# A change to a kernel

A Trainium2 kernel in raw Bass. Each change is traced through the code before it is run; then its result is given, and at the end why.

## The inputs

From the reference program:

~~~python
D_MODEL = 2048
BATCH = 1
SEQ = 256
DEPTH = 1
GRID_W = 64
CTX_LEN = 256
MIX_WIDTH = D_MODEL
DA_HEADS = 8
DA_QK_DIM = 64
DA_V_DIM = 2 * DA_QK_DIM
DA_WIDTH = DA_HEADS * DA_V_DIM
NA_HEADS = 8
NA_HEAD_DIM = 128
NA_WIDTH = NA_HEADS * NA_HEAD_DIM
NA_WIN_ROWS = 8
NA_WIN_COLS = 16
Q_BLOCK = 128
ROPE_BASE = 10000.0
NORM_EPS = 1e-6
SUBLN_EPS = 1e-5
IN_COLS = 4 * DA_WIDTH + 4 * NA_WIDTH
NA_OFF = 4 * DA_WIDTH
CHUNK = 64
D_MIX = D_MODEL
D_CONV = D_MIX // 2
D_MLSTM = D_MIX - D_CONV
CONV_K = 3
M_HEADS = 8
M_HEAD_DIM = D_MLSTM // M_HEADS
D_IN = 3 * D_CONV + 4 * D_MLSTM + 2 * M_HEADS
PEER_HEADS = 8
N_KEYS = 128
N_EXPERTS = N_KEYS * N_KEYS
PEER_TOPK = 16
PEER_QDIM = 256
PEER_HALF = PEER_QDIM // 2
PEER_BLOCK = 128
ALPHA = (2 * DEPTH) ** 0.25
BETA = (8 * DEPTH) ** -0.25
LN_EPS = 1e-5
_drawn_inputs = setup_inputs
def setup_inputs(seed=0):
    out = dict(first_inputs(seed))
    for name, value in second_inputs(seed + 1).items():
        if name != "x":
            out[name + "_2"] = value
    return out
def setup_inputs(seed=0):
    import zlib
    import numpy as np
    out = dict(_drawn_inputs(seed))
    spreads = {}
    factors = {'norm_g': 8.0,
     'b_mod': 3.572,
     'lam_q1': 8.0,
     'lam_k1': 8.0,
     'lam_q2': 3.851,
     'lam_k2': 8.0,
     'subln_g': 8.0,
     'rpb': 8.0,
     'ln_in_b_2': 4.67,
     'conv_b_2': 8.0,
     'mh_norm_g_2': 5.159,
     'ln1_b_2': 5.065,
     'ln2_b_2': 5.616}
    for name, (base, spread) in spreads.items():
        noise = np.random.default_rng([zlib.crc32(name.encode()), seed]).standard_normal(out[name].shape)
        drawn = base * np.exp(spread * noise) if base else spread * noise
        out[name] = __import__('jax').numpy.asarray(drawn.astype(out[name].dtype))
    for name, factor in factors.items():
        out[name] = (out[name] * factor).astype(out[name].dtype)
    return out
~~~

## The kernel

This version passes the check below. Parts that the changes do not touch are left out, as marked.

~~~python
import concourse.bass as bass
from concourse import mybir
from contextlib import ExitStack, contextmanager
T = 256
D = 2048
P = 128
KT = D // P
TT = T // P
WA = 1024
HEADS = 8
SLAB = 1024
LAMBDA_INIT = 0.2
# ... lines 13 to 17 left out
NRAW = 4
C_IDENT, C_ONES, C_TRI, C_IOTA = 0, 128, 256, 384
# ... lines 20 to 26 left out
def peer_block_kernel(nc, io):
# ... lines 28 to 51 left out
    with ctx:
        def keep(name, shape, dt=F):
            return ctx.enter_context(nc.sbuf_tensor(name, shape, dt))
        raw = keep("raw", [P, NRAW, SLAB])
# ... lines 56 to 66 left out
        def pairs(eng, before, body, items=2 * HEADS):
# ... lines 68 to 83 left out
        def load_slabs(sp, src, base, first, last):
            def one(reg, off):
# ... lines 86 to 89 left out
                sp.dma_start(raw[:, off % NRAW, :], src(src_at)).then_inc(raw_ready[off % NRAW], 16)
# ... lines 91 to 97 left out
        def round_slab(act, reg, m):
            raw_wait(act, (reg, m))
            for x, half in enumerate(HALVES):
                act.wait_ge(multiplied, halves(reg, m) + (x + 1))
                act.activation(w_hi[m % 2][:, half], raw[:, m % NRAW, half], ACT.Copy).then_inc(hi_ready, 1)
        def split_slab(dve, reg, m):
            for x, half in enumerate(HALVES):
                dve.wait_ge(hi_ready, halves(reg, m) + (x + 1))
                dve.tensor_tensor(w_lo[m % 2][:, half], raw[:, m % NRAW, half], w_hi[m % 2][:, half].bitcast(F),
# ... lines 107 to 133 left out
        PS = ctx.enter_context(nc.psum_tensor("PS", [P, 8, 512], F))
        cst = keep("cst", [P, C_KEEP])
        ident = cst[:, C_IDENT:C_IDENT + P]
# ... lines 137 to 177 left out
        def transpose_z(pe, src, b, z_tr, from_act, from_dve):
            if b >= 4:
                pe.wait_ge(from_dve if b % 2 else from_act, b // 2 - 1)
            for k in range(2):
                for t in range(TT):
                    last = pe.transpose(PS[:, BANKS[b % 4], (2 * k + t) * P:(2 * k + t + 1) * P],
                                        src[:, t, (2 * b + k) * P:(2 * b + k + 1) * P], ident)
# ... lines 185 to 220 left out
        def head_act(act, y, g, x_hi, m, z_tr, from_act, from_dve, head_hi, parted):
            def hi(b):
                act.wait_ge(from_dve if b % 2 else from_act, b // 2 + 1)
                act.activation(x_hi[:, 2 * b:2 * b + 2, :], y[:, b % 4, :, :], ACT.Copy).then_inc(head_hi, 1)
# ... lines 225 to 261 left out
                        c = slice(k * 512, (k + 1) * 512)
                        last = mm3(pe, outs[t], (x_hi[:, kk, tok], x_lo[:, kk, tok]), (w_hi[n % 2][:, c], w_lo[n % 2][:, c]),
                                   False, kk == KT - 1)
                        if t:
                            last.then_inc(multiplied, 1)
                if t == 0:
                    last.then_inc(first_tile, 1)
        def scale_of(dve, step, t):
            step(dve.reciprocal(mv[:, t, 4:5], mv[:, t, 3:4]))
            return dve.scalar_tensor_tensor(mv[:, t, 6:7], mv[:, t, 0:1], -1.0, mv[:, t, 4:5], ALU.mult, ALU.mult)
        def z_act(act, to, t, cols):
            act.activation(to[:, t, cols], h_buf[:, t, cols], ACT.Identity, bias=mv[:, t, 6:7], scale=mv[:, t, 4:5])
        def z_dve(dve, to, t, cols):
            dve.tensor_scalar(to[:, t, cols], h_buf[:, t, cols], mv[:, t, 4:5], mv[:, t, 6:7], ALU.mult, ALU.add)
        def finish_piece(dve, hz, n, par, par_in, made):
            x, t, c = n // 8, n // 4 % 2, n % 4
            if n == 0:
                dve.wait_ge(par_in[0], par_in[1])
            if n == 8:
                dve.wait_ge(made, 8)
            piece = hz[:, t, c * 512:(c + 1) * 512]
            dve.tensor_tensor(piece, piece, par[x][:, c * 512:(c + 1) * 512], (ALU.mult, ALU.add)[x]).then_inc(made, 1)
        h_buf = nc.alloc_sbuf_tensor_at("h_buf", [P, TT, D], F, offset=H_OFFSET)
        stats = keep("stats", [P, TT, 4, 6])
        mv = keep("mv", [P, TT, 8])
        lnc = keep("lnc", [P, 4, KT])
        with ExitStack() as first:
            def buf(name, shape, dt=F, where=first):
                return where.enter_context(nc.sbuf_tensor(name, shape, dt))
            csta = buf("csta", [P, C_ALL - C_KEEP])
            perm = csta[:, C_PERM - C_KEEP:C_PERM - C_KEEP + P]
            cos_t = csta[:, C_COS - C_KEEP:C_COS - C_KEEP + T]
            sin_t = csta[:, C_SIN - C_KEEP:C_SIN - C_KEEP + T]
            na_mask = csta[:, C_NAMASK - C_KEEP:C_NAMASK - C_KEEP + 64]
            gateT = buf("gateT", [P, KT])
            csilu = buf("csilu", [P, KT, 2])
            cc = nc.alloc_sbuf_tensor_at("cc", [P, KT, 2, P // 2], F, offset=H_OFFSET)
            bm = buf("bm", [P, 48 + KT])
            lam = buf("lam", [P, 8])
            o_a = buf("o_a", [P, TT, WA])
            o_b = buf("o_b", [P, TT, WA])
            ss = buf("ss", [P, 3, HEADS, TT])
            sub_g = buf("sub_g", [P, P])
            late = first.enter_context(ExitStack())
            x_at = nc.sbuf_base
            x_hi = buf("x_hi", [P, KT, 2 * T], R, late)
            x_lo = buf("x_lo", [P, KT, 2 * T], R, late)
            with ExitStack() as ph:
                xs = buf("xs", [P, 4, D], F, ph)
                xT = buf("xT", [P, KT, 2 * T], F, ph)
                junk = xT[:, 4:8, :].rearrange("p a b -> p (a b)")
                cin = buf("cin", [P, KT, 2], F, ph)
                cex = buf("cex", [P, KT, 2], F, ph)
                lamv = buf("lamv", [P, 4, 64], F, ph)
                lamp = buf("lamp", [P, 2, 64], F, ph)
                ms = buf("ms", [P, 4, 4], F, ph)
                mk = buf("mk", [P, KT, 2, 2], F, ph)
                ab = buf("ab", [P, KT, 2], F, ph)
                c_hi = buf("c_hi", [P, KT, 2], R, ph)
                c_lo = buf("c_lo", [P, KT, 2], R, ph)
                pick2 = buf("pick2", [P, 2], F, ph)
                srow = buf("srow", [P, 512], F, ph)
                c_rows = nc.alloc_sbuf_tensor_at("c_rows", [P, KT, 4, P // 4], R, offset=H_OFFSET + KT * P * 4)
                x_in = [sem(f"x_in{i}") for i in range(4)]
                c_in = sem("c_in")
                exp_c, silu_c, rows_c, sq, rms_asked, rms_given, normed, tr, tr_out, tr_outv, lam_asked, lam_given = (
                    sem(n) for n in ("exp_c", "silu_c", "rows_c", "sq", "rms_asked", "rms_given", "normed", "tr", "tr_out", "tr_outv",
                                     "lam_asked", "lam_given"))
                shift_hi, shift_lo, shift_mm, shift_row, shift_tr, shifted, scale_mm, scaled, affine, x_round = (
                    sem(n) for n in ("shift_hi", "shift_lo", "shift_mm", "shift_row", "shift_tr", "shifted", "scale_mm", "scaled",
                                     "affine", "x_round"))
                N_EACH = N_MOD // 2
                def shift_place(i):
                    return i if i < 8 else 8 + 2 * (i - 8) + 1
                def scale_place(i):
                    return 8 + 2 * i if i < N_EACH - 8 else N_EACH + i
                def place_free(sp, n):
                    for i in range(N_EACH):
                        if shift_place(i) == n:
                            sp.wait_ge(shift_lo, 2 * i + 2)
# ... lines 342 to 347 stand in the diff
                    @blk.sync
                    def _(sp):
                        sp.dma_start(cin[:, :, :], io["c_cols"]).then_inc(c_in, 16)
                        for n in range(N_MOD):
                            if n >= NRAW:
                                place_free(sp, n - NRAW)
                            sp.dma_start(raw[:, n % NRAW, :], src_mod(n)).then_inc(raw_ready[n % NRAW], 16)
                        for n in range(NRAW):
                            place_free(sp, N_MOD - NRAW + n)
                            sp.dma_start(raw[:, n, :], src_a(n)).then_inc(raw_ready[n], 16)
                    @blk.gpsimd
                    def _(pool):
                        clear_last_stage(pool)
                        small_load(pool, cst[:, :], io["consts"][:, 0:C_KEEP])
                        small_load(pool, csta[:, :], io["consts"][:, C_KEEP:C_ALL])
                        small_load(pool, bm[:, :], io["mod_cols"])
                        small_load(pool, lamv[:, :, :].rearrange("p a b -> p (a b)"), bcast(io["lam_in"]))
                        with loop(pool, KT - 2) as k:
                            pool.wait_ge(x_round, k + 1)
                            pool.tensor_tensor(x_lo[:, k, :], xT[:, k, :], x_hi[:, k, :].bitcast(F), ALU.subtract)
                    @blk.scalar
                    def _(act):
                        for t in range(4):
                            act.dma_start(xs[:, t, :], io["x" if t < 2 else "ctx"][(t % 2) * P:(t % 2 + 1) * P, :])\
                               .then_inc(x_in[t], 16)
                        act.wait_ge(c_in, 16)
                        act.activation(cex[:, :, :], cin[:, :, :], ACT.Exp, scale=-1.0).then_inc(exp_c, 1)
                        act.sem_inc(hi_ready, 2 * N_MOD)
                        def square(t):
                            act.wait_ge(x_in[t], 16)
                            if t:
                                act.wait_ge(sq, t)
                            act.activation(junk[:, :], xs[:, t, :], ACT.Square, accum_out=ms[:, t, 0:1]).then_inc(sq, 1)
                        def shift_round(i):
                            m = shift_place(i)
                            raw_wait(act, (None, m))
                            for x, half in enumerate(HALVES):
                                if i >= 2:
                                    act.wait_ge(shift_mm, 2 * (i - 2) + x + 1)
                                act.activation(w_hi[i % 2][:, half], raw[:, m % NRAW, half], ACT.Copy).then_inc(shift_hi, 1)
                        def rounded(k):
                            act.wait_ge(affine, k + 1)
                            act.activation(x_hi[:, k, :], xT[:, k, :], ACT.Copy).then_inc(x_round, 1)
                        square(0)
                        for i in range(8):
                            shift_round(i)
                            if i in (1, 3, 5):
                                square((i + 1) // 2)
                        for t in range(4):
                            act.wait_ge(rms_asked, t + 1)
                            act.activation(ms[:, t, 2:3], ms[:, t, 1:2], ACT.Sqrt).then_inc(rms_given, 1)
                        for p in range(N_EACH - 8):
                            shift_round(8 + p)
                            if p % 8 == 0:
                                act.wait_ge(shift_mm, 2 * (p + 8))
                                if p:
                                    act.wait_ge(shift_tr, p // 8)
                                act.activation(srow[:, :], PS[:, 6 + p // 8 % 2, :], ACT.Copy).then_inc(shift_row, 1)
# ... lines 406 to 412 stand in the diff
                        act.wait_ge(shift_tr, 3)
                        act.activation(srow[:, :], PS[:, 7, :], ACT.Copy).then_inc(shift_row, 1)
                        act.wait_ge(lam_asked, 1)
                        act.activation(lam[:, 2:4], lam[:, 0:2], ACT.Exp).then_inc(lam_given, 1)
                        for k in range((N_EACH - 8 - 5) // 2 + 1, KT):
                            if k == KT - 1:
                                act.wait_ge(shift_mm, 2 * N_EACH)
                                round_slab(act, None, base["a"])
                            rounded(k)
                    @blk.vector
                    def _(dve):
                        step = chain(dve, "dve0")
                        dve.wait_ge(exp_c, 1)
                        step(dve.tensor_scalar(cex[:, :, :], cex[:, :, :], 1.0, None, ALU.add))
                        step(dve.reciprocal(cex[:, :, :], cex[:, :, :]))
                        step(dve.tensor_tensor(csilu[:, :, :], cin[:, :, :], cex[:, :, :], ALU.mult))
                        step(dve.tensor_copy(c_hi[:, :, :], csilu[:, :, :]))
                        step(dve.tensor_tensor(c_lo[:, :, :], csilu[:, :, :], c_hi[:, :, :].bitcast(F), ALU.subtract))
                        for a, part in enumerate((c_hi, c_lo)):
                            i = dve.tensor_copy(c_rows[:, :, 2 * a:2 * a + 2, :],
                                                part[:, :, :].bitcast(F)[:, :, :, None].broadcast_to([P, KT, 2, P // 4]))
                        i.then_inc(rows_c, 1)
                        dve.tensor_copy(cc[:, :, :, :], csilu[:, :, :, None].broadcast_to([P, KT, 2, P // 2])).then_inc(silu_c, 1)
                        def shift_split(i):
                            m = shift_place(i)
                            for x, half in enumerate(HALVES):
                                dve.wait_ge(shift_hi, 2 * i + x + 1)
                                dve.tensor_tensor(w_lo[i % 2][:, half], raw[:, m % NRAW, half], w_hi[i % 2][:, half].bitcast(F),
                                                  ALU.subtract).then_inc(shift_lo, 1)
                        def ask(t):
                            dve.wait_ge(sq, t + 1)
                            dve.tensor_scalar(ms[:, t, 1:2], ms[:, t, 0:1], 1.0 / D, 1e-6, ALU.mult, ALU.add)\
                               .then_inc(rms_asked, 1)
                        biases = bm[:, 0:2 * KT].rearrange("p (a k) -> p k a", a=2)
                        def shifts(c):
                            dve.wait_ge(shift_tr, c + 1)
                            four = slice(4 * c, 4 * c + 4)
                            dve.tensor_tensor(mk[:, four, 0, :], PS[:, 6 + c % 2, 0:8].rearrange("p (k w) -> p k w", w=2),
# ... lines 451 to 457 stand in the diff
                            step(dve.scalar_tensor_tensor(ab[:, k, :], mk[:, k, 1, :], 1.0,
                                                          bm[:, 48 + k:49 + k].broadcast_to([P, 2]), ALU.add, ALU.mult))
                            dve.wait_ge(shifted, k // 4 + 1)
                            if k % 2 == 0:
                                dve.wait_ge(tr_out, k // 2 + 1)
                            else:
                                dve.wait_ge(tr_outv, k // 2 + 1)
                            for w in range(2):
                                part = xT[:, k, w * T:(w + 1) * T]
                                i = dve.tensor_scalar(part, part, ab[:, k, w:w + 1], mk[:, k, 0, w:w + 1], ALU.mult, ALU.add)
                            i.then_inc(affine, 1)
                        for i in range(8):
                            shift_split(i)
                            if i in (0, 2, 4, 6):
                                ask(i // 2)
                        for t in range(4):
                            dve.wait_ge(rms_given, t + 1)
                            step(dve.reciprocal(ms[:, t, 3:4], ms[:, t, 2:3]))
                            dve.tensor_scalar(xs[:, t, :], xs[:, t, :], ms[:, t, 3:4], None, ALU.mult).then_inc(normed, 1)
# ... lines 477 to 491 stand in the diff
                            if k == KT - 4:
                                shifts(3)
                                dve.wait_ge(lam_given, 1)
                                step(dve.tensor_tensor(lam[:, 4:5], lam[:, 3:4], lam[:, 2:3], ALU.subtract))
                                dve.tensor_scalar(lam[:, 7:8], lam[:, 4:5], -LAMBDA_INIT, None, ALU.add)
                            modulate(k)
                            if k == KT - 2:
                                dve.sem_inc(lo_ready, 2 * N_MOD)
                                split_slab(dve, None, base["a"])
                        for k in range(KT - 2, KT):
                            dve.wait_ge(x_round, k + 1)
                            dve.tensor_tensor(x_lo[:, k, :], xT[:, k, :], x_hi[:, k, :].bitcast(F), ALU.subtract)
                    @blk.tensor
                    def _(pe):
                        pe.sem_inc(multiplied, 4 + 2 * N_MOD)
                        pe.wait_ge(rows_c, 1)
                        def shift(i):
                            for k in range(2):
                                pe.wait_ge(shift_lo, 2 * i + k + 1)
                                if i % 8 == 0 and k == 0 and i >= 16:
                                    pe.wait_ge(shifted, i // 8 - 1)
                                col = slice(k * 512, (k + 1) * 512)
                                kk = 2 * (i % 8) + k
                                rows = c_rows[:, kk, :, :].rearrange("p w c -> p (w c)")
                                pe.matmul(PS[:, 6 + i // 8 % 2, :], rows, w_hi[i % 2][:, col], start=(kk == 0), stop=False)
                                pe.matmul(PS[:, 6 + i // 8 % 2, :], rows, w_lo[i % 2][:, col], start=False, stop=(kk == KT - 1))\
                                    .then_inc(shift_mm, 1)
                        def turn_rows(c):
                            pe.wait_ge(shift_row, c + 1)
                            pe.wait_ge(small, 64)
                            for b in range(4):
                                last = pe.matmul(PS[:, 6 + c % 2, 2 * b:2 * b + 2], srow[:, b * P:(b + 1) * P], pick2[:, :],
                                                 start=True, stop=True)
# ... lines 525 to 536 stand in the diff
                        for i in range(8):
                            shift(i)
                        pe.wait_ge(silu_c, 1)
                        for p in range(N_EACH):
                            scale(p)
                            if p < N_EACH - 8:
                                shift(8 + p)
# ... lines 544 to 555 stand in the diff
                if g == 0:
                    dve.tensor_scalar(ss[:, 1, :, :], ss[:, 0, :, :], 1.0 / P / part, 1e-5 / part, ALU.mult, ALU.add)\
                       .then_inc(mean, 1)
                if 1 <= g < 5:
                    g3 = o_b[:, (g - 1) // 2, (g - 1) % 2 * 512:((g - 1) % 2 + 1) * 512].rearrange("p (h c) -> p h c", c=P)
                    step(dve.tensor_tensor(g3, g3, sub_g[:, None, :].broadcast_to([P, 4, P]), ALU.mult))
                if g == 5:
                    dve.wait_ge(root, 1)
                    step(dve.reciprocal(ss[:, 2, :, :], ss[:, 0, :, :]))
                if 6 <= g < 6 + HEADS:
                    for t in range(TT):
                        at = slice((g - 6) * P, (g - 5) * P)
                        dve.scalar_tensor_tensor(o_a[:, t, at], o_a[:, t, at], ss[:, 2, g - 6, t:t + 1], o_b[:, t, at],
                                                 ALU.mult, ALU.mult)
            def mask_bias(dve, n):
                if n == 0:
                    dve.wait_ge(bias_in, 64)
                b = bias[:, n // HEADS, n % HEADS, :].rearrange("p (r c) -> p r c", c=64)
                dve.tensor_tensor(b, b, na_mask[:, None, :].broadcast_to([P, 4, 64]), ALU.add)
            def project(half_name, q_sb, k_sb, v_sb, g_sb, rope, nxt, ph, more_loads):
                n = half_name
                m0 = base[n]
                src = src_a if n == "a" else src_b
                acc_free, copied, permuted, perm_free, mean, root = (
                    sem(f"{x}_{n}") for x in ("acc_free", "copied", "permuted", "perm_free", "mean", "root"))
                if rope:
                    staged = buf(f"staged_{n}", [P, 2, T], F, ph)
                    roped = buf(f"roped_{n}", [P, 2, 2, T], F, ph)
                else:
                    diag = o_b[:, 0, 0:512].rearrange("p (b c) -> p b c", b=4)
                    diag_made, gate_mm, gate_out = (sem(x) for x in ("diag_made", "gate_mm", "gate_out"))
                with stage() as blk:
                    @blk.sync
                    def _(sp):
                        load_slabs(sp, src, base[n], NRAW, N_WIN_A)
                        load_slabs(sp, nxt[0], nxt[1], 0, NRAW)
                    @blk.gpsimd
                    def _(pool):
                        clear_last_stage(pool)
                        more_loads(pool)
                    @blk.scalar
                    def _(act):
                        act.sem_inc(acc_free, 2)
                        for part, dst, width in ((0, q_sb, T), (1, k_sb, 2 * T)):
                            m1 = m0 + 16 * part
                            with loop(act, HEADS, 2) as j:
                                for u in range(2):
                                    round_slab(act, j * 2, m1 + 2 * u + 1)
                                    round_slab(act, j * 2, m1 + 2 * u + 2)
                                    wait_multiplied(act, j * 2, m1 + 2 * u + 2)
                                    if not rope:
                                        act.activation(dst[:, j + u, :], PS[:, u, 0:width], ACT.Copy).then_inc(acc_free, 1)
                                        continue
                                    act.wait_ge(perm_free, j + (8 * part + u + 1))
                                    if part:
                                        act.activation(dst[:, j + u, T:2 * T], PS[:, u, T:2 * T], ACT.Copy)
                                    act.activation(staged[:, u, :], PS[:, u, 0:T], ACT.Copy).then_inc(acc_free, 1)
                        for part, dst, nt in ((2, v_sb, 4), (3, g_sb, 2)):
                            for c in range(2):
                                m1 = m0 + 16 * part + 8 * c
                                for g in range(8):
                                    if n == "b" or m1 + g + 1 < m0 + N_WIN_A:
                                        round_slab(act, None, m1 + g + 1)
                                    if n == "b" and (part, c, g) == (2, 0, 2):
                                        act.wait_ge(mean, 1)
                                        act.activation(ss[:, 0, :, :], ss[:, 1, :, :], ACT.Sqrt).then_inc(root, 1)
                                    gq = (8 * c + g) // 2 - 1
                                    if n == "b" and part == 3 and g % 2 == 0 and 0 <= gq < 4:
                                        act.wait_ge(gate_mm, gq + 1)
                                        act.activation(gate_b[:, gq * 512:(gq + 1) * 512], PS[:, 6 + gq % 2, :], ACT.Copy)\
                                           .then_inc(gate_out, 1)
                                wait_multiplied(act, None, m1 + 8)
                                for t in range(nt):
                                    i = act.activation(dst[:, t, c * 512:(c + 1) * 512], PS[:, 4 * ((c + 1) % 2) + t, :],
                                                       ACT.Copy if part == 2 else ACT.Silu)
                                i.then_inc(copied, 1)
                    @blk.vector
                    def _(dve):
                        if rope:
                            dve.sem_inc(perm_free, 2)
# ... lines 636 to 649 left out
                        for g in range(32 if n == "b" else 31):
                            split_slab(dve, None, m0 + 32 + g + 1)
                            if n == "b":
# ... lines 653 to 655 left out
                                if 16 <= g < 24 and g % 2 == 0:
# ... lines 657 to 659 left out
                                    for b in range(4):
                                        i = dve.tensor_scalar(diag[:, b, :], ident, gateT[:, 4 * gq + b:4 * gq + b + 1], None, ALU.mult)
# ... lines 662 to 696 left out
            def attend_a(q_sb, k_sb, v_sb, g_sb, ph):
# ... lines 698 to 710 left out
                with stage() as blk:
# ... lines 712 to 730 left out
                    def _(pe):
# ... lines 732 to 752 left out
                        def gate_slab(reg, n, half):
# ... lines 754 to 757 left out
                            for j in range(8):
                                last = pe.matmul(PS[:, 5 + 2 * (n % 2), 0:P], raw[:, (2 * n + half) % NRAW, j * P:(j + 1) * P],
# ... lines 760 to 762 left out
                        def item(reg, e):
                            t = e % 2
                            pe.wait_ge(attn, past(reg, e + 1, 2))
                            for c in range(4):
                                last = pe.transpose(PS[:, 4, c * P:(c + 1) * P], at_[:, t, c * P:(c + 1) * P], ident)
# ... lines 768 to 821 left out
                    def _(act):
# ... lines 823 to 829 left out
                        def item(reg, e):
                            t = e % 2
                            act.wait_ge(attnT, past(reg, e + 1, 2))
                            act.activation(atT[:, t, :], PS[:, 4, :], ACT.Copy).then_inc(attnT_sb, 1)
# ... lines 834 to 839 left out
                            act.activation(o_a[:, t, feats], PS[:, 6, 0:P], ACT.Copy).then_inc(o_out, 1)
# ... lines 841 to 849 left out
            def attend_b(q_sb, k_sb, v_sb, g_sb, bias, ph):
# ... lines 851 to 858 left out
                with stage() as blk:
# ... lines 860 to 871 left out
                    def _(pe):
# ... lines 873 to 886 left out
                        def item(reg, e):
                            t = e % 2
                            pe.wait_ge(exps, past(reg, e + 1, 2))
                            for c in range(4):
                                last = pe.transpose(PS[:, 4 + t, c * P:(c + 1) * P], at_[:, t, c * P:(c + 1) * P], ident)
# ... lines 892 to 924 left out
                    def _(act):
# ... lines 926 to 931 left out
                        def item(reg, e):
                            t = e % 2
                            act.wait_ge(attnT, past(reg, e + 1, 2))
                            act.activation(atT[:, t, :], PS[:, 4 + t, :], ACT.Copy).then_inc(attnT_sb, 1)
# ... lines 936 to 939 left out
                            act.activation(o_b[:, t, feats], PS[:, 6 + t, 0:P], ACT.Copy,
# ... lines 941 to 983 left out
            with ExitStack() as ph:
# ... lines 985 to 991 left out
                tr, rnd, cp, ob_gated, xin, gated, resid, squared, asked, given, weighted, scaled, first_tile, padded = (
                    sem(x + "_1") for x in ("tr", "rnd", "cp", "ob_gated", "xin", "gated", "resid",
                                            "squared", "asked", "given", "weighted", "scaled", "first_tile", "padded"))
                m0 = base["out"]
                with stage() as blk:
# ... lines 997 to 1009 left out
                    def _(pe):
                        both = [o_a, o_b]
                        def turn(b):
# ... lines 1013 to 1015 left out
                            for k in range(2):
                                for t in range(TT):
                                    kk = 2 * b + k
                                    src = both[kk // 8][:, t, (kk % 8) * P:(kk % 8 + 1) * P]
                                    last = pe.transpose(PS[:, b % 4, (2 * k + t) * P:(2 * k + t + 1) * P], src, ident)
# ... lines 1021 to 1035 left out
                    def _(act):
                        def turned(b):
                            act.wait_ge(tr, b + 1)
                            act.activation(oc_hi[:, 2 * b:2 * b + 2, :], PS[:, b % 4, :].rearrange("p (k t) -> p k t", k=2),
                                           ACT.Copy).then_inc(rnd, 1)
# ... lines 1041 to 1061 left out
                        act.wait_ge(scaled, 1)
# ... lines 1063 to 1066 left out
                        act.wait_ge(scaled, 2)
                        z_act(act, h_buf, 1, slice(D // 2, D))
                    @blk.vector
                    def _(dve):
# ... lines 1071 to 1137 left out
                        scale_of(dve, step, 0).then_inc(scaled, 1)
# ... lines 1139 to 1142 left out
                        scale_of(dve, step, 1).then_inc(scaled, 1)
                        dve.wait_ge(scaled, 2)
# ... lines 1145 to 1190 left out
        (a_copied, c_copied, zed, conved, mixed_hi, mixed, scores, tri, exps, wts, nums, num_sb, hms, asked_c, given_c, recip_c,
         scaled, tr_c, rnd_c, cp_c) = (
            sem(x + "_3") for x in ("a_copied", "c_copied", "zed", "conved", "mixed_hi", "mixed", "scores", "tri", "exps", "wts",
                                    "nums", "num_sb", "hms", "asked_c", "given_c", "recip_c", "scaled", "tr_c", "rnd_c", "cp_c"))
# ... lines 1195 to 1202 left out
        with stage() as blk:
# ... lines 1204 to 1232 left out
            def _(pe):
# ... lines 1234 to 1256 left out
                for c in range(4):
                    if c >= 2:
                        pe.wait_ge(vo_free, c - 1)
                    for g in range(8):
                        token_slab(pe, [PS[:, 2 * (c % 2) + t, :] for t in range(TT)], None, m0 + 32 + 8 * c + g, g, h_hi, h_lo)
                        if (c, g) == (0, 4):
                            pe.wait_ge(g_dve, 1)
                            pe.wait_ge(acc_free, 2 * HEADS + 2)
                            for a in range(2):
                                for t in range(TT):
                                    last = pe.transpose(PS[0:HEADS, 7, a * T + t * P:a * T + (t + 1) * P], lg[:, t, 4 * a, :], ident)
# ... lines 1268 to 1309 left out
                for i, (c, g) in enumerate(OUT2):
# ... lines 1311 to 1325 left out
                    if i in (8, 10):
                        pe.wait_ge(scaled, 2 * HEADS)
                        pe.wait_ge(c_copied, HEADS)
                        pe.wait_ge(zed, HEADS)
                        for b in range(i - 8, i - 6):
                            if b >= 2:
                                pe.wait_ge(cp_c, b - 1)
                            for k in range(2):
                                for t in range(TT):
                                    last = pe.transpose(PS[:, 6 + b % 2, (2 * k + t) * P:(2 * k + t + 1) * P],
                                                        hm[:, t, 2 * b + k, :], ident)
                            last.then_inc(tr_c, 1)
            @blk.scalar
            def _(act):
                head_act(act, y_in, 0, h_hi, m0, z_tr, from_act, from_dve, head_hi, parted)
                act.sem_inc(acc_free, 2)
                def query_key(reg, dst, n, part, u, rounds=(0, 1)):
# ... lines 1343 to 1346 left out
                    act.activation(dst[:, past(reg, n), :], PS[:, 6 + u, 0:T], ACT.Copy).then_inc(acc_free, 1)
# ... lines 1348 to 1350 left out
                act.activation(wg_hi[:, :, :], wg[:, :, :], ACT.Copy).then_inc(wg_round, 1)
# ... lines 1352 to 1358 left out
                for c in range(4):
                    for g in range(8):
# ... lines 1361 to 1367 left out
                        if i == 6:
                            act.wait_ge(g_tr, 1)
                            act.activation(row[:, 0:2, :], PS[0:HEADS, 7, :].rearrange("p (a t) -> p a t", a=2), ACT.Copy)\
# ... lines 1371 to 1374 left out
                        if i == 14:
                            act.wait_ge(g_trb, 1)
                            act.activation(colb[:, :, :, :].rearrange("p t a h -> p (t a h)"), PS[:, 7, 0:32], ACT.Copy)\
# ... lines 1378 to 1381 left out
                    for t in range(TT):
                        if c < 2:
                            i = act.activation(v2[:, t, 4 * c:4 * c + 4, 0:P],
                                               PS[:, 2 * (c % 2) + t, :].rearrange("p (h e) -> p h e", h=4), ACT.Copy)
# ... lines 1386 to 1389 left out
                def a_copy(e):
# ... lines 1391 to 1393 left out
                    act.activation(a_sb[:, e % 2, :], PS[:, 5, 0:T], ACT.Copy).then_inc(a_copied, 1)
                def c_copy(e):
# ... lines 1396 to 1398 left out
                    act.activation(c_sb[:, e % 2, :], PS[:, 6, 0:T], ACT.Copy).then_inc(c_copied, 1)
# ... lines 1400 to 1406 left out
                def num_copy(e):
# ... lines 1408 to 1410 left out
                    act.activation(num[:, e % 2, :, :], PS[:, 4, 0:2 * (P + 1)].rearrange("p (t e) -> p t e", t=2),
                                   ACT.Copy).then_inc(num_sb, 1)
                def mix_round(e):
                    act.wait_ge(conved, e + 1)
                    act.activation(mix_hi[:, e, :], yc[:, e % 2, 1, :], ACT.Copy).then_inc(mixed_hi, 1)
# ... lines 1416 to 1429 left out
                for i in range(N_OUT2):
# ... lines 1431 to 1438 left out
                    if i == 6:
                        act.wait_ge(recip_c, 1)
                        for h in range(HEADS):
                            n = HEADS + h
                            act.activation(hm[:, 1, h, :], hm[:, 1, h, :], ACT.Copy, scale=hv[:, n, 4:5]).then_inc(scaled, 1)
                    if 8 <= i < 12:
                        b = i - 8
                        act.wait_ge(tr_c, b + 1)
                        act.activation(mix_hi[:, 8 + 2 * b:10 + 2 * b, :], PS[:, 6 + b % 2, :].rearrange("p (k t) -> p k t", k=2),
                                       ACT.Copy).then_inc(rnd_c, 1)
# ... lines 1449 to 1458 left out
            def _(dve):
# ... lines 1460 to 1592 left out
                for i in range(N_OUT2):
# ... lines 1594 to 1605 left out
                    if i == 5:
# ... lines 1607 to 1609 left out
                        for h in range(HEADS):
                            dve.tensor_scalar(hm[:, 0, h, :], hm[:, 0, h, :], hv[:, h, 4:5], None, ALU.mult).then_inc(scaled, 1)
# ... lines 1612 to 1663 left out
        with ExitStack() as ph:
# ... lines 1665 to 1701 left out
            def round_half(act, m, x, done):
                raw_wait(act, (None, m))
                act.wait_ge(multiplied, done)
                act.activation(w_hi[m % 2][:, HALVES[x]], raw[:, m % NRAW, HALVES[x]], ACT.Copy).then_inc(hi_ready, 1)
            def split_half(dve, m, x, rounded):
                dve.wait_ge(hi_ready, rounded)
                dve.tensor_tensor(w_lo[m % 2][:, HALVES[x]], raw[:, m % NRAW, HALVES[x]], w_hi[m % 2][:, HALVES[x]].bitcast(F),
# ... lines 1709 to 1712 left out
            with stage() as blk:
# ... lines 1714 to 1855 left out
                def split_weights(act, dve, j, u):
                    n = past(j, u)
                    if act is not None:
                        act.wait_ge(weighed, n // 2 * 2 + 2 if j is None else j + 2)
                        wait_multiplied(act, None if j is None else j * 2, v0 - 4 + 2 * u + 2)
                        act.activation(wj_hi[u % 2][:, :], wt[:, n, :], ACT.Copy).then_inc(wj_round, 1)
# ... lines 1862 to 1866 left out
                def _(act):
# ... lines 1868 to 1871 left out
                    act.activation(qp[:, 0, :], PS[:, 6, 0:T], ACT.Copy).then_inc(q_free, 1)
                    def query(reg, n):
# ... lines 1874 to 1877 left out
                        act.activation(qp[:, n % 2, :], PS[:, 2 + n % 2, 0:T], ACT.Copy).then_inc(q_free, 1)
# ... lines 1879 to 1904 left out
                    def wide(reg, j):
# ... lines 1906 to 1910 left out
                        act.activation(part[:, j % 2, :], PS[:, 6 + j % 2, T:2 * T], ACT.Copy).then_inc(low_out, 1)
# ... lines 1912 to 1943 left out
                def _(dve):
# ... lines 1945 to 2044 left out
                    step(dve.tensor_tensor(eq[:, 0, 0, 0:P], ident, cst[:, C_IOTA:C_IOTA + P], ALU.mult))
# ... lines 2046 to 2156 left out
    half = lambda o: np.concatenate([feature_slabs(w_in[:, o:o + 2 * WA]), token_slabs(w_in[:, o + 2 * WA:o + 4 * WA])])
# ... lines 2158 to 2200 left out
~~~

## The check

Each version is built for the chip and then run in the instruction-level simulator with its race detector on. The run must end, and the outputs must be finite and agree with the reference within bounds. A version can fail by a data race, a semaphore race, a deadlock, NaN or inf, wrong values, a read of memory that it has not written, or a refusal by the build. The simulator fills memory that was never written with NaN and refuses most reads of bytes that still belong to an earlier tile.

## Change 1, to the kernel above

~~~diff
--- before.py
+++ after.py
@@ -342,6 +342,8 @@
                         if scale_place(i) == n:
                             sp.wait_ge(scale_mm, i + 1)
                 FIRST_TURN = 2
+                def scale_at(k):
+                    return PS[:, 2 + k % 4, 0:P]
                 def turns_at(p):
                     return range(2 * (p - FIRST_TURN), 2 * (p - FIRST_TURN) + 2) if 0 <= p - FIRST_TURN < KT // 2 else ()
                 with stage() as blk:
@@ -406,7 +408,7 @@
                             for k in turns_at(p - 1):
                                 if k % 2 == 0:
                                     act.wait_ge(tr, k + 1)
-                                    act.activation(xT[:, k, :], PS[:, k % 4, :], ACT.Copy).then_inc(tr_out, 1)
+                                    act.activation(xT[:, k, :], PS[:, k % 2, :], ACT.Copy).then_inc(tr_out, 1)
                             if p % 2 == 1 and p >= 5:
                                 rounded((p - 5) // 2)
                         act.wait_ge(shift_mm, 2 * N_EACH)
@@ -451,7 +453,7 @@
                                               biases[:, four, 0][:, :, None].broadcast_to([P, 4, 2]), ALU.add).then_inc(shifted, 1)
                         def modulate(k):
                             dve.wait_ge(scale_mm, 2 * k + 2)
-                            i = dve.tensor_tensor(mk[:, k, 1, :], PS[:, 4 + k % 2, 0:P].rearrange("p (w c) -> p w c", w=2)[:, :, 0],
+                            i = dve.tensor_tensor(mk[:, k, 1, :], scale_at(k).rearrange("p (w c) -> p w c", w=2)[:, :, 0],
                                                   biases[:, k, 1:2].broadcast_to([P, 2]), ALU.add)
                             i.then_inc(scaled, 1)
                             dve.wait_ge(scaled, k + 1)
@@ -477,15 +479,15 @@
                         dve.wait_ge(small, 64)
                         step(dve.tensor_tensor(pick2[:, :], ident[:, 0:64:32], ident[:, 64:P:32], ALU.add))
                         for p in range(N_EACH - 8):
+                            if p % 2 == 0 and p >= 4:
+                                modulate((p - 4) // 2)
                             shift_split(8 + p)
                             if p % 8 == 1:
                                 shifts(p // 8)
                             for k in turns_at(p - 1):
                                 if k % 2 == 1:
                                     dve.wait_ge(tr, k + 1)
-                                    dve.tensor_copy(xT[:, k, :], PS[:, k % 4, :]).then_inc(tr_outv, 1)
-                            if p % 2 == 0 and p >= 4:
-                                modulate((p - 4) // 2)
+                                    dve.tensor_copy(xT[:, k, :], PS[:, k % 2, :]).then_inc(tr_outv, 1)
                         step(dve.tensor_tensor(lamp[:, :, :], lamv[:, 0:4:2, :], lamv[:, 1:4:2, :], ALU.mult))
                         dve.tensor_reduce(lam[:, 0:2], lamp[:, :, :], X, ALU.add).then_inc(lam_asked, 1)
                         for k in range((N_EACH - 8 - 4) // 2, KT):
@@ -525,12 +527,12 @@
                             last.then_inc(shift_tr, 1)
                         def scale(i):
                             k, half = i // 2, i % 2
-                            if half == 0 and k >= 2:
-                                pe.wait_ge(scaled, k - 1)
+                            if half == 0 and k >= 4:
+                                pe.wait_ge(scaled, k - 3)
                             m = scale_place(i)
                             raw_wait(pe, (None, m))
                             for j in range(8):
-                                last = pe.matmul(PS[:, 4 + k % 2, 0:P], raw[:, m % NRAW, j * P:(j + 1) * P],
+                                last = pe.matmul(scale_at(k), raw[:, m % NRAW, j * P:(j + 1) * P],
                                                  cc[:, 8 * half + j, :, :].rearrange("p w c -> p (w c)"),
                                                  start=(half == 0 and j == 0), stop=(half == 1 and j == 7))
                             last.then_inc(scale_mm, 1)
@@ -544,12 +546,12 @@
                             if p % 8 == 0:
                                 turn_rows(p // 8)
                             for k in turns_at(p):
-                                if k >= 4:
-                                    pe.wait_ge(tr_out if k % 2 == 0 else tr_outv, k // 2 - 1)
+                                if k >= 2:
+                                    pe.wait_ge(tr_out if k % 2 == 0 else tr_outv, k // 2)
                                 for t in range(4):
                                     if k == 0:
                                         pe.wait_ge(normed, t + 1)
-                                    last = pe.transpose(PS[:, k % 4, t * P:(t + 1) * P], xs[:, t, k * P:(k + 1) * P], ident)
+                                    last = pe.transpose(PS[:, k % 2, t * P:(t + 1) * P], xs[:, t, k * P:(k + 1) * P], ident)
                                 last.then_inc(tr, 1)
             def weigh_a(dve, step, g, mean, root):
                 part = (1.0 - LAMBDA_INIT) ** 2
~~~

### Trace

1. The hunks in order.
- Hunk 1 adds `scale_at(k)` = `PS[:, 2 + k % 4, 0:P]`: banks 2 to 5, shape [128, 128].
- Hunk 2: the ScalarE copy of even turns reads bank `k % 2` instead of `k % 4`; semaphores `tr`, `tr_out`.
- Hunk 3: `modulate(k)` reads `scale_at(k)` instead of bank `4 + k % 2`; `scale_mm`, `scaled`.
- Hunk 4: `modulate` moves to the top of the VectorE trip; the odd-turn copy reads bank `k % 2`; `tr_outv`, `shifted`, `affine`.
- Hunk 5: `scale(i)` writes `scale_at(k)` and waits `scaled >= k - 3` from k = 4.
- Hunk 6: transposes write bank `k % 2` and wait `tr_out` or `tr_outv >= k // 2` from k = 2.

2. Loop sizes. `N_MOD` is left out. `scale(i)` has k = i // 2 up to 15 and `modulate(15)` waits `scale_mm >= 32`, so N_EACH = 32. ScalarE and VectorE run p = 0..23, TensorE p = 0..31. `turns_at(p)` is 2(p-2), 2(p-2)+1 for p = 2..9. New bank map: turns 0 and 1, scales 2 to 5, shifts 6 and 7. The three sets are disjoint.

3. Turn banks: can a transpose overwrite a bank before its copy ends? Even k goes to bank 0, read only by ScalarE; odd k goes to bank 1, read only by VectorE. Turn 2 waits `tr_out >= 1`, the copy of turn 0. Turn 3 waits `tr_outv >= 1`, the copy of turn 1. Turn 8 waits `tr_out >= 4`, copies 0, 2, 4, 6. Turn 14 waits `tr_out >= 7` (copy 12), and turn 15 waits `tr_outv >= 7` (copy 13). Each wait names the previous user of the bank, and each increment sits on the copy itself. The copies wait `tr >= k + 1`, incremented by the last transpose; the Trainium skill, "TensorE: Matmul & The Clock Gate", states that matmuls complete in program order. The next write into the other bank does not collide with the copy.

4. Scale banks. k = 0..3 take banks 2, 3, 4, 5 with no wait; nothing else in this stage writes them now. k = 4 (bank 2) waits `scaled >= 1`, the PSUM read of `modulate(0)`. k = 9 (bank 3) waits 6, `modulate(5)`, bank 3. k = 15 (bank 5) waits 12, `modulate(11)`, bank 5. The read waits `scale_mm >= 2k + 2`, both halves, and touches columns 0 and 64, both written. Each group begins with `start=(half == 0 and j == 0)` and is alone in its bank, so no other `start` clears its bits. One PSUM input to VectorE is legal.

5. The moved `modulate`: are its waits produced earlier on the same queue? It waits `shifted >= k // 4 + 1` and `tr_outv >= k // 2 + 1`, both incremented by VectorE.
- `modulate(0)` at the top of p = 4 needs `shifts(0)`, issued at p = 1.
- `modulate(4)` at p = 12 needs `shifts(1)` at p = 9; `modulate(8)` at p = 20 needs `shifts(2)` at p = 17; `shifts(3)` stands before `modulate(12)`.
- `modulate(1)` at p = 6 needs copy 1, issued at p = 3; `modulate(9)` at p = 22 needs copy 9, issued at p = 7.
All precede. The loop covers k = 0..9 and the tail starts at (32-8-4)//2 = 10. The new neighbour `shift_split` writes `w_lo`, which `modulate` does not touch; `xT[:, k]` is still guarded by `tr_out`, `tr_outv` and `affine`.

6. Does a cross-engine cycle arise? Engine needs per trip p, in order:
- TensorE: `scale(p)` (slab, `scaled`), `shift(8+p)` (needs `shift_split(8+p)`), `turn_rows` (needs the `srow` copy), turns of p (need the copies of the turns of p-1, issued in trip p of ScalarE and VectorE).
- VectorE: `modulate((p-4)/2)` needs `scale_mm >= p - 2`, that is `scale(p-3)`; `shift_split(8+p)` needs `shift_round(8+p)`; `shifts` needs `turn_rows` of p-1; the copy needs turns of p-1.
- ScalarE: `shift_round(8+p)` needs `shift_mm >= 2(6+p)+2`, TensorE trip p-2; the `srow` copy needs `shift(7+p)`; the copy needs turns of p-1; `rounded((p-5)/2)` needs `modulate` of trip p-1.

Trip 3: TensorE turn 2 waits for copy 0, in ScalarE trip 3 after `shift_round(11)`, which needs only trip 1. Turn 3 waits for copy 1, in VectorE trip 3 after `shift_split(11)`. Neither needs TensorE trip 3.
Trip 4: `modulate(0)` needs `scale(1)` and `tr_out >= 1` (ScalarE trip 3); then split 12 and copy 3.
Trip 8: `scale(8)` needs `modulate(0)`. ScalarE copies `srow` after `shift_mm >= 32` (trip 7) and `shift_tr >= 1`, then copy 10. `turn_rows(1)` writes bank 7, which step 2 keeps apart from the new banks.
Trip 9: `shifts(1)` needs TensorE trip 8, then copy 13 releases turn 15. ScalarE copy 12 stands before `rounded(2)`. Trip 10 copies turns 14 and 15.
Every copy that TensorE trip p awaits depends on TensorE trips below p, so the shorter ring closes no loop.

7. The tail. In general `scale(p)` needs `modulate(p/2 - 4)`, VectorE trip p-4. `scale(24)` needs 9 increments (`modulate(8)`, trip 20). `scale(28)` needs `modulate(10)`, which follows `lam_asked` and needs `scale_mm >= 22`. `scale(30)` needs `modulate(11)`, which needs 24. `turn_rows(3)` at p = 24 needs `shift_row >= 4`, after `shift_mm >= 64` from trip 23. `shifts(3)` and `lam_given` then follow. The chain runs to `modulate(15)` at 32.

8. Slab ring. Places are shift 8+q at 9+2q and scale q at 8+2q for q < 24; place n waits for the release of n-4. Scale p needs `scale(p-2)` done. Shift slab 8+p needs `shift_split(6+p)`, VectorE trip p-2. A `modulate` now stands ahead of that split, needing `scale(p-5)`, long issued. Places 56..63 hold `scale(24..31)` and depend on earlier scales and on splits 30 and 31. The first `src_a` slab waits for place 60, `scale(28)`, which step 7 releases before `split_slab` at k = 14. The head of `place_free` and `raw_wait` are unchanged, the latter left out.

9. Semaphores. No increment is added or removed. `tr_out` has ScalarE as its only incrementer, `tr_outv` and `scaled` VectorE, each in program order, so every new value names one instruction. The stage barrier and the clearing of semaphores are left out.

10. Weighing. No fault was found: the banks are disjoint, the reuse waits match the ring depths 2 and 4, and the waits point to earlier trips. The riskiest new access is the transpose into `PS[:, k % 2, ...]` right after the previous copy, closed by `pe.wait_ge(tr_out if k % 2 == 0 else tr_outv, k // 2)`. The values computed are the same as before, so this version is expected to pass.

Verdict before the run: it passes the check (chance of passing: 93 in 100).

### Result

The version passed the check. It also gave the right result on a Trainium2 chip.

## Why change 1 passed

A near version failed with a data race:

~~~text
PsumBankConflict: PSUM bank conflict (core 0): PE WRITE(PS) and the earlier DVE READ(PS) both use PSUM bank 4, partitions 0-31, and nothing orders them: the earlier instruction is DVE instruction #48 and engine PE is only synchronized with DVE instructions through #46.
Prior Instruction I-562 : DVE TensorTensor wait:S[scale_mm]>=2 out=[dt.float32@mk_set+2:[[64, 128], [1, 2]]] in=[dt.float32@PS_set+2048:[[4096, 128], [64, 2]], dt.float32@bm_set+16:[[64, 128], [0, 2]]] op=AluOpType.add  update:S[scaled]++1
[cut]
~~~

From that version to this one (the hunks that bear on the fault; 3 others are left out):

~~~diff
--- before.py
+++ after.py
@@ -344,5 +344,5 @@
                 FIRST_TURN = 2
                 def scale_at(k):
-                    return PS[:, 4 + k % 2, k // 2 % 4 * P:(k // 2 % 4 + 1) * P]
+                    return PS[:, 2 + k % 4, 0:P]
                 def turns_at(p):
                     return range(2 * (p - FIRST_TURN), 2 * (p - FIRST_TURN) + 2) if 0 <= p - FIRST_TURN < KT // 2 else ()
@@ -528,6 +528,6 @@
                         def scale(i):
                             k, half = i // 2, i % 2
-                            if half == 0 and k >= 8:
-                                pe.wait_ge(scaled, k - 7)
+                            if half == 0 and k >= 4:
+                                pe.wait_ge(scaled, k - 3)
                             m = scale_place(i)
                             raw_wait(pe, (None, m))
~~~

The weakest place is the scale ring. TensorE writes it while VectorE reads earlier results in `modulate`. The deciding rule comes from the Trainium skill, "PSUM — Partial Sum Buffer": two engines on one bank and quadrant collide even at different columns, so PSUM is guarded by bank, not by address.

The near version packed eight column slots into banks 4 and 5 with `PS[:, 4 + k % 2, k // 2 % 4 * P:...]` and waited only from `k >= 8`. The message names I-562, the read after `scale_mm>=2` at `PS_set+2048` (4 × 512, bank 4). That is `modulate(0)`. The PE write is likely the k = 2 group, at columns 128 to 255 of bank 4, which had no wait on `scaled`.

Here `PS[:, 2 + k % 4, 0:P]` gives four groups a bank each, and `pe.wait_ge(scaled, k - 3)` makes k = 4 wait for that same read before it reuses bank 2. The original kernel used banks `4 + k % 2` safely through `pe.wait_ge(scaled, k - 1)`.

Banks 2 and 3 were taken from the transposes. These now use `k % 2` and wait `k // 2` on `tr_out` or `tr_outv`, the copy of turn k − 2. The chip run of this version also gave the right result.

The trace in hindsight. Step 4 decided it: one scale group per bank, with `scaled >= k - 3` naming the last reader of that bank. Steps 2 and 3 closed the bank map and the transpose ring. Step 2 derived N_EACH = 32 from the loops because `N_MOD` is left out. Step 8 rested on the left-out `raw_wait`, and step 9 on the left-out stage barrier and semaphore clearing. The pass settles those doubts: no deadlock, data race or semaphore race was reported.

To carry over. When a PSUM ring between TensorE and VectorE or ScalarE is deepened or moved, count its depth in banks, not in column slots. Check that each reuse wait names the last reader of that bank and that rings giving up banks get tighter waits.
